# A change to a kernel

A Trainium2 kernel in Tile. Each change is traced through the code before it is run; then its result is given, and at the end why.

## The inputs

From the reference program:

~~~python
D_MODEL = 1024
BATCH = 1
SEQ = 512
DEPTH = 2
HEAD_DIM = 64
HEADS_PER_GROUP = 4
GROUP_WIDTH = HEADS_PER_GROUP * HEAD_DIM
N_MIXERS = 4
D_MIX = N_MIXERS * GROUP_WIDTH
MLA_Q_RANK = 192
MLA_KV_RANK = 128
MLA_NOPE_DIM = HEAD_DIM
MLA_ROPE_DIM = 32
MLA_V_DIM = HEAD_DIM
ROPE_THETA = 10000.0
Q_BLOCK = 128
MOBA_BLOCK = 256
MOBA_TOPK = 3
MOBA_Q_CHUNK = 32
CONV_WIDTH = 31
NUM_BUCKETS = 32
MAX_DISTANCE = 1024
NORM_EPS = 1e-6
COLS_MLA = MLA_Q_RANK + MLA_KV_RANK + MLA_ROPE_DIM
COLS_SB = 3 * GROUP_WIDTH
COLS_MOBA = 3 * GROUP_WIDTH
COLS_CONV = 2 * GROUP_WIDTH
COLS_GATE = D_MIX
D_IN_PROJ = COLS_MLA + COLS_SB + COLS_MOBA + COLS_CONV + COLS_GATE
SPLITS = [COLS_MLA, COLS_MLA + COLS_SB, COLS_MLA + COLS_SB + COLS_MOBA,
          COLS_MLA + COLS_SB + COLS_MOBA + COLS_CONV]
kernel_name = "hymba_mla_stickbreak_moba_conformer"
_drawn_inputs = setup_inputs
def setup_inputs(seed: int = 0) -> dict:
    key = jax.random.key(seed)
    ks = jax.random.split(key, 16)
    f32 = jnp.float32
    def nrm(k, shape, fan_in):
        return jax.random.normal(k, shape, f32) * (fan_in ** -0.5)
    def gain(k, shape):
        return 1.0 + 0.05 * jax.random.normal(k, shape, f32)
    return {
        "x": jax.random.normal(ks[0], (BATCH, SEQ, D_MODEL), f32),
        "pre_norm_g": gain(ks[1], (DEPTH, D_MODEL)),
        "w_in": nrm(ks[2], (DEPTH, D_MODEL, D_IN_PROJ), D_MODEL),
        "mla_q_norm_g": gain(ks[3], (DEPTH, MLA_Q_RANK)),
        "mla_w_uq": nrm(ks[4], (DEPTH, MLA_Q_RANK, HEADS_PER_GROUP * (MLA_NOPE_DIM + MLA_ROPE_DIM)), MLA_Q_RANK),
        "mla_kv_norm_g": gain(ks[5], (DEPTH, MLA_KV_RANK)),
        "mla_w_ukv": nrm(ks[6], (DEPTH, MLA_KV_RANK, HEADS_PER_GROUP * (MLA_NOPE_DIM + MLA_V_DIM)), MLA_KV_RANK),
        "rel_bias": 0.2 * jax.random.normal(ks[7], (NUM_BUCKETS, HEADS_PER_GROUP), f32),
        "conv_dw_w": nrm(ks[8], (DEPTH, CONV_WIDTH, GROUP_WIDTH), CONV_WIDTH),
        "conv_dw_b": 0.02 * jax.random.normal(ks[9], (DEPTH, GROUP_WIDTH), f32),
        "conv_ln_g": gain(ks[10], (DEPTH, GROUP_WIDTH)),
        "conv_ln_b": 0.02 * jax.random.normal(ks[11], (DEPTH, GROUP_WIDTH), f32),
        "conv_pw_w": nrm(ks[12], (DEPTH, GROUP_WIDTH, GROUP_WIDTH), GROUP_WIDTH),
        "conv_pw_b": 0.02 * jax.random.normal(ks[13], (DEPTH, GROUP_WIDTH), f32),
        "w_out": nrm(ks[14], (DEPTH, D_MIX, D_MODEL), D_MIX),
        "post_norm_g": gain(ks[15], (DEPTH, D_MODEL)),
    }
def setup_inputs(seed=0):
    import zlib
    import numpy as np
    out = dict(_drawn_inputs(seed))
    spreads = {}
    factors = {'mla_q_norm_g': 6.989,
     'mla_kv_norm_g': 3.938,
     'conv_ln_b': 3.807,
     'conv_dw_b': 2.779,
     'conv_pw_b': 3.793}
    for name, (base, spread) in spreads.items():
        noise = np.random.default_rng([zlib.crc32(name.encode()), seed]).standard_normal(out[name].shape)
        drawn = base * np.exp(spread * noise) if base else spread * noise
        out[name] = __import__('jax').numpy.asarray(drawn.astype(out[name].dtype))
    for name, factor in factors.items():
        out[name] = (out[name] * factor).astype(out[name].dtype)
    return out
~~~

## The kernel

This version passes the check below. Parts that the changes do not touch are left out, as marked.

~~~python
import math
from contextlib import ExitStack
import numpy as np
import concourse.bass as bass
import concourse.tile as tile
from concourse import mybir
from concourse._compat import with_exitstack
F32 = mybir.dt.float32
F32R = mybir.dt.float32r
BF16 = mybir.dt.bfloat16
AF = mybir.ActivationFunctionType
ALU = mybir.AluOpType
AX = mybir.AxisListType
PSUM = bass.MemoryType.PSUM
P = 128
S = 512
D = 1024
NT = S // P
KT = D // P
DEPTH = 2
NH = 4
HD = 64
GW = NH * HD
QR = 192
KVR = 128
RD = 32
CW = 31
NB = 32
MAXD = 1024
EPS = 1e-6
RSD = 1.0 / math.sqrt(D)
NEG = -1.0e30
C_SB = QR + KVR + RD
C_MOBA = C_SB + 3 * GW
C_CONV = C_MOBA + 3 * GW
C_GATE = C_CONV + 2 * GW
CHUNKS = {n: C_SB + i * GW for i, n in enumerate(("vC", "vB", "cg", "ca", "g3", "g0", "m0", "m1", "g2", "b0", "b1", "g1"))}
KORDER = (6, 7, 0, 1, 4, 5, 2, 3)
V_QG = 0
V_KVG = 2
V_DW = 3
V_DWB = V_DW + 2 * CW
V_LNG = V_DWB + 2
V_LNB = V_LNG + 2
V_PWB = V_LNB + 2
V_N = V_PWB + 2
K_TAB = 0
K_CK = K_TAB + 2 * S
K_SK = K_CK + NT * RD
K_N = K_SK + NT * RD
BW = S + P
NPB = 3 * (NT - 1) + NT
PVSEQ = ((0, 0), (0, 2), (0, 3), (1, 3), (1, 2), (1, 1), (1, 0), (0, 1))
FORDER = ('vC', 'cg', 'ca', 'g0', 'm0', 'm1', 'g2', 'b0', 'g3', 'b1', 'vB', 'g1')
WORDER = FORDER[:1] + ("uq", "uq2", "ukv") + FORDER[1:-1] + ("pw",) + FORDER[-1:]
FLAST = int(FORDER[-1][1])
AORDER = (('mla', 0), ('mla', 1), ('moba', 0), ('moba', 1), ('sb', 0), ('sb', 1))
LAG = 330
LAG0 = 110
DMA_RAMP = 800.0
CONV_NS = 205000.0
TAP_LATE = 40
TAP_EARLY = 100
SPARE = 2000.0
XW = (None, ('T1', 1), ('vC', 1), ('vC', 2))
WARM_AT = 9000
BPN = 360.0
FBS = 1
SPARE0 = 1500.0
PR = {'low0': 60, 'low': 60, 'hs': 50, 'lat': 50, 'ev': 50, 'vev': 60, 'va': 65, 'cq': 40, 'q': 35, 'cn': -40, 'pw': -5, 'pv': 12, 'ys': 85, 'ye': 70, 'xn': 20, 'xs': 10, 'bd': -40, 'pre': 70, 'u0': 0, 'u1': 0, 'u2': 21, 'u3': 1}
BANKS = {"acc": 6, "sc": 2}
ENGINE = {"dvx": "dve", "plm": "pool"}
PORT = ("dvx", "pool")
WT = {'pe': 0.078, 'dve': 0.691, 'act': 0.0, 'pool': 0.094, 'sp': 0.496}
class Buf:
    def __init__(self, ap, tag, idx, at):
        self.ap, self.tag, self.idx, self.at, self.uses, self.also = ap, tag, idx, at, 1, None
class Flow:
    def __init__(self):
        self.clock, self.tasks, self.n, self.table, self.dma, self.ring, self.ev, self.free = {}, [], 0, None, 0.0, 0.0, {}, {}
        self.port = []
    def start(self, q):
        t = max(self.clock.get(ENGINE.get(q[0], q[0]), 0.0), q[2])
        if q[0] in PORT:
            for a, b in self.port:
                if a < t + q[1] and t < b:
                    t = b
        return t
    def spawn(self, prio, gen):
        task = [prio, self.n, gen, None]
        self.n += 1
        self.tasks.append(task)
        self.tasks.sort(key=lambda a: a[:2])
        self.resume(task, None)
    def resume(self, task, v):
        try:
            task[3] = task[2].send(v)
        except StopIteration:
            self.tasks.remove(task)
    def run(self):
        while self.tasks:
            best = None
            for task in self.tasks:
                q = task[3]
                if callable(q):
                    v = q()
                    if v is not None:
                        best = None
                        self.resume(task, v)
                        break
                    continue
                if isinstance(q, list):
                    q = min(q, key=lambda a: self.start(a) + a[1] + a[5])
                start = self.start(q)
                swap = 1283.0 if len(q) > 3 and q[3] and q[3] != self.table else 0.0
                key = start + WT[ENGINE.get(q[0], q[0])] * (q[4] if len(q) > 4 and q[4] is not None else task[0]) + swap * 0.5
                if best is None or key < best[0]:
                    best = (key, start + swap, task, q)
            else:
                if best is None:
                    raise RuntimeError("no task can go on")
                _, start, task, q = best
                end = self.clock[ENGINE.get(q[0], q[0])] = start + q[1]
                if q[0] in PORT:
                    self.port = sorted(self.port + [(start, end)])[-24:]
                if len(q) > 3 and q[3]:
                    self.table = q[3]
                end += self.lag()
                self.resume(task, (q[0], end) if isinstance(task[3], list) else end)
    def lag(self):
        return LAG if ("h", 0, 0) in self.ev else LAG0
    def wait(self, *names):
        return (yield lambda: max(self.ev[n] for n in names) if all(n in self.ev for n in names) else None)
    def mark(self, name, t):
        self.ev[name] = t
    def landed(self, t, nbytes):
        self.ring = max(self.ring, t) + 460.0
        self.dma = max(self.dma, self.ring + 650.0) + nbytes / BPN
        return self.dma + 1000.0
    def slot(self, *tags):
        def pick():
            c = [(self.free[tag][i][0], tag, i) for tag in tags for i in range(len(self.free[tag]))]
            if not c:
                return None
            _, tag, i = min(c)
            at, idx = self.free[tag].pop(i)
            return tag, idx, at
        return (yield pick)
    def drop(self, buf, t):
        buf.at = max(buf.at, t)
        buf.uses -= 1
        if buf.uses == 0:
            self.free[buf.tag].append((buf.at, buf.idx))
            if buf.also:
                self.drop(buf.also, buf.at)
def pe(n):
    return max(107, 3 + n / 2.255)
def pe32(n):
    return n / 0.6
def act(n):
    return 60 + 0.85 * n
def acta(n):
    return 180 + 0.85 * n
def dve(n):
    return 69 + 1.04 * n
def dve2(n):
    return 130 + 0.52 * n
def pool(n):
    return 150 + 2.1 * n
@with_exitstack
def trunk(ctx, tc, x, pre_g, w_in, w_sm, vecs, w_out, post_g, rel_bias, consts, onehot, out):
    nc = tc.nc
    V, A, G, PE = nc.vector, nc.scalar, nc.gpsimd, nc.tensor
    pEng, aEng, vEng, xEng, gEng, mEng, sEng = "pe", "act", "dve", "dvx", "pool", "plm", "sp"
    fl = Flow()
    spawn, wait, mark, drop = fl.spawn, fl.wait, fl.mark, fl.drop
    cp = ctx.enter_context(tc.tile_pool(name="cp", bufs=1))
    big = ctx.enter_context(tc.tile_pool(name="big", bufs=1))
    ap = ctx.enter_context(tc.tile_pool(name="ap", bufs=1))
    sm = ctx.enter_context(tc.tile_pool(name="sm", bufs=1))
    ps = ctx.enter_context(tc.tile_pool(name="ps", bufs=1, space=PSUM))
    dr = ctx.enter_context(tc.tile_pool(name="dr", bufs=1, space=bass.MemoryType.DRAM))
    RING = {"qk": (S, 12), "v": (NT * 2 * GW, 2), "sg": (S, 4), "yt": (256, 4), "zb": (S + 1, 2), "ob": (S, 2),
# ... lines 184 to 190 left out
    def take(tag, name, n=None, dt=F32, uses=1):
        tag, idx, at = yield from fl.slot(*((tag,) if isinstance(tag, str) else tag))
        if tag in BANKS:
            t = ps.tile([P, 512], F32, name=name, tag=f"{tag}{idx}", bufs=1)
        else:
            t = ap.tile([P, RING[tag][0]], dt, name=name, tag=f"{tag}_{idx}", bufs=1)
        b = Buf(t if n is None else t[:, :n], tag, idx, at)
        b.uses = uses
        return b
    def small(tag, n=1, bufs=8):
        if n <= 8:
            tag, bufs = "s8", 12
        return sm.tile([P, n], F32, name=tag, tag=tag, bufs=bufs)
    def load(dst, src, ready, nbytes):
        t = yield sEng, 60, ready
        nc.sync.dma_start(dst, src)
        return fl.landed(t, nbytes)
    cst = cp.tile([P, K_N], F32, name="cst")
    ident = cp.tile([P, P], F32, name="ident")
# ... lines 210 to 212 left out
    x1 = dr.tile([S, D], F32, name="x1")
    scratch = dr.tile([P, NH, BW], F32, name="scratch")
    vec = [cp.tile([P, V_N], F32, name=f"vec{l}", tag=f"vec{l}") for l in range(DEPTH)]
    mhalf = cp.tile([P, 8], F32, name="mhalf")
    sqf = cp.tile([P, NT, 3], F32, name="sqf")
    sqb = cp.tile([P, NT, 5], F32, name="sqb")
    sst = [cp.tile([P, NT, 5], F32, name=f"ss{l}", tag=f"ss{l}") for l in range(DEPTH)]
    mask = cp.tile([P, S + 1], F32, name="mask")
    hs = [big.tile([P, KT, S], F32R, name=n, tag=n, bufs=1) for n in ("hH", "hL")]
    ys = [big.tile([P, KT, S], F32R, name=n, tag=n, bufs=1) for n in ("yH", "yL")]
    def setup():
# ... lines 224 to 226 left out
        G.affine_select(out=ident, in_=ident, pattern=[[-1, P]], compare_op=ALU.not_equal, fill=1.0, base=0, channel_multiplier=1)
        mark("id", t)
        t = yield mEng, 70, 0
        G.memset(mhalf, -0.5)
        t = yield mEng, 70, 0
        G.memset(sqf, EPS)
        t = yield mEng, 70, 0
        G.memset(sqb, EPS)
        for l in range(DEPTH):
            t = yield mEng, 70, 0
            G.memset(sst[l], EPS)
        t = yield mEng, 800, 0
        G.memset(mask, 0.0)
        t = yield mEng, 420, t
        G.affine_select(out=mask[:, S - P :], in_=mask[:, S - P :], pattern=[[-1, P + 1]], compare_op=ALU.is_ge,
                        fill=NEG, base=0, channel_multiplier=1)
        mark("mask", t)
    def first_table():
        w = small("w0")
        t = yield vEng, 70, 0
        V.memset(w, 0.0)
        t = yield aEng, 200, t, "sig"
        A.activation(w, w, AF.Sigmoid)
    def load_consts():
        yield from wait("go")
        t = yield from load(cst, consts, 0, 128 * K_N * 4)
        mark("cst", t)
        for l in range(DEPTH):
            t = yield from load(vec[l], vecs[l], 0, 128 * V_N * 4)
            mark(("vec", l), t)
    def rsq(ss, n, inv, t):
        v, r = small(f"v{n}", n, 4), small(f"r{n}", n, 6)
        t = yield xEng, 70, t
        V.tensor_scalar(v, ss, inv, EPS, ALU.mult, ALU.add)
        t = yield gEng, 630, t
        G.tensor_tensor(r, v, mhalf[:, :n], ALU.pow)
        return r, t
    def either(n, t):
        busy = any(("cx", l, 0) in fl.ev and ("ca", l, 1) not in fl.ev for l in range(DEPTH))
        e, t = yield [(xEng, dve(n), t, None, None, SPARE0 if ("h", 0, NT - 1) not in fl.ev else SPARE if busy else 300.0), (gEng, pool(n), t, None, None, 0.0)]
        return (V if e == xEng else G), t
    units, w1h = {}, {}
    def feeder():
        yield lambda: fl.ev.get("x0")
        for key, src, n, nu, nk, w1 in feed:
            for kq in range(nu):
                raw = yield from take(("w", "v") if key == (0, "T1") else "raw", "raw", nk * n)
                src_ = src[:, kq * nk * n : (kq + 1) * nk * n]
                t = yield from load(raw.ap, src_, raw.at, 128 * nk * n * 4)
                mark(("raw", key, kq), (raw, t))
                if key == (0, "T1") and kq == 0:
                    fl.dma += DMA_RAMP
                if key == (0, "vC") and kq == 3:
                    mark("go", t)
# ... lines 281 to 309 left out
    def low_part(key, i, raw, r3, h, lo, n, t, b):
        e, t = yield from either(n, t)
        e.tensor_tensor(lo, r3, h.bitcast(F32), ALU.subtract)
        drop(raw, t)
        units[key, i] = (h, lo, t, b)
    def unit(key, i):
        return (yield lambda: units.get((key, i)))
    def weight(key, k):
        h, lo, t, b = yield from unit(key, k // 2)
        return h[:, k % 2, :], lo[:, k % 2, :], t, b
    def split(dh, dl, src, n, t, eng=None):
        t = yield aEng, act(n), t
        A.copy(dh, src)
        if eng is gEng:
            e, t = yield from either(n, t)
            e.tensor_tensor(dl, src, dh.bitcast(F32), ALU.subtract)
        else:
            t = yield vEng, dve(n), t
            V.tensor_tensor(dl, src, dh.bitcast(F32), ALU.subtract)
        return t
    def build_bias():
        yield from wait("go")
        rb = small("rb", NH)
        rr = cp.tile([2 * NB, NH], F32R, name="rr")
# ... lines 334 to 339 left out
        t0 = yield xEng, 70, t0
        V.tensor_copy(rr, rb[: 2 * NB, :])
        t0 = yield xEng, 70, t0
        V.tensor_tensor(rr[NB:, :], rb[NB : 2 * NB, :], rr[NB:, :].bitcast(F32), ALU.subtract)
        t1 = yield xEng, dve2(S), max(t1, oh.at)
# ... lines 345 to 365 left out
    def load_bias(h):
        b = yield from take("bias", f"bias{h}")
        t0 = yield from wait("bias")
        src = bass.AP(scratch.tensor, scratch.offset + h * BW + P - 1, [[NH * BW - 1, P], [1, S]])
        b.at = yield from load(b.ap, src, max(t0, b.at), 128 * S * 4)
        return b
    def warm_zero():
        z = yield from take("bias", "warm", 192)
        t = yield mEng, 100, 0
        G.memset(z.ap, 0.0)
        mark("z", (z, t))
# ... lines 377 to 390 left out
    def gains(l):
        b = yield from take("v", "g2")
        g2 = b.ap.rearrange("p (a d) -> p a d", a=2)
        t = yield from load(g2[:, 0, :], post_g[l : l + 1, :].to_broadcast([P, D]), b.at, P * D * 4)
        if l < DEPTH - 1:
            t = yield from load(g2[:, 1, :], pre_g[l + 1 : l + 2, :].to_broadcast([P, D]), b.at, P * D * 4)
        mark(("g2", l + 1), (b, g2, t))
        b.uses = 1 if l == DEPTH - 1 else 5
    def load_x(l, t):
        b = yield from take("pt", "xt", D)
        b.at = yield from load(b.ap, (x if l == 0 else x1)[t * P : (t + 1) * P, :], b.at, P * D * 4)
        mark(f"x{t}", b.at)
        return b
    def rms(ss, ready):
        s1, r = small("s1"), small("r1")
        t = yield vEng, 75, max(ready)
        V.tensor_reduce(s1, ss, AX.X, ALU.add)
        t = yield gEng, 630, t
        G.tensor_tensor(r, s1, mhalf[:, :1], ALU.pow)
        return r, t
    def square(src, dst, t):
        jk = yield from take("ob", "jk", 256)
        t = yield aEng, acta(256), max(t, jk.at)
        A.activation(jk.ap, src, AF.Square, scale=RSD, accum_out=dst)
        drop(jk, t)
        return t
    def first_gain():
        ones = yield from take("yt", "ones", P)
        t0 = yield vEng, 70, 0
        V.memset(ones.ap[:1, :], 1.0)
        g = yield from take("w", "g0", D)
        g.at = yield from load(g.ap[:1, :], pre_g[0:1, :], 0, 4096)
# ... lines 423 to 433 left out
        xt = yield from load_x(0, t)
        jk = yield from take("ob", "jk")
        jk2 = jk.ap.bitcast(BF16)
        ts = yield aEng, acta(512), max(xt.at, jk.at)
        A.activation(jk2[:, :512], xt.ap[:, :512], AF.Square, scale=RSD, accum_out=sqf[:, t, 0:1])
        td = yield xEng, dve(512), max(xt.at, jk.at)
        V.tensor_tensor_reduce(jk2[:, 512:], xt.ap[:, 512:], xt.ap[:, 512:], 1.0 / D, 0.0, ALU.mult, ALU.add, sqf[:, t, 1:2])
        drop(jk, max(ts, td))
        r, tr_ = yield from rms(sqf[:, t, :], [ts, td])
        n = 4 if t == 0 else 2
        xt.uses = n
# ... lines 445 to 453 left out
    def h_done(l, t, a, te):
        mark(("h", l, t, a), te)
        if ("h", l, t, 1 - a) in fl.ev:
            mark(("h", l, t), te)
    def boundary(l, t):
        xt, sq = yield lambda: fl.ev.get(("x", l, t))
        r, tr_ = yield from rms(sqb[:, t, :], sq)
        gb, g2, tg = yield lambda: fl.ev.get(("g2", l))
        for a in range(2):
            h = yield from take("ob", "h")
            c = slice(a * 512, a * 512 + 512)
            tt = yield xEng, 663, max(tr_, tg, h.at)
            V.scalar_tensor_tensor(h.ap, xt.ap[:, c], r[:, 0:1], g2[:, 1, c], ALU.mult, ALU.mult)
            yield from flip_h(l, t, a, h, h.ap, tt)
        drop(gb, tt)
        drop(xt, tt)
    def flip_h(l, t, a, h, hp, tt, nb=4):
        tr = yield from take("acc", "tr", nb * P)
        tr3 = tr.ap.rearrange("p (b c) -> p b c", b=nb)
        mark("flip", tt)
        for b in range(nb):
            tp = yield pEng, 107, max(tt, tr.at)
            PE.transpose(tr3[:, b, :], hp[:, b * P : (b + 1) * P], ident)
        drop(h, tp)
        sl = (slice(None), slice(a * nb, a * nb + nb), slice(t * P, (t + 1) * P))
        spawn(PR["hs"] + (0 if l else FBS) * t, h_split(l, t, a, nb, sl, tr3, tr, tp))
    def h_split(l, t, a, nb, sl, tr3, tr, tp):
        te = yield aEng, act(nb * P), tp
        A.copy(hs[0][sl], tr3)
        mark(("hH", l, t, a), te)
        te = yield vEng, dve(nb * P), te
# ... lines 485 to 492 left out
    def first_latents():
        yield from wait(("hH", 0, 0, 0))
        a = yield from take("acc", "lat")
        o = a.ap[:, :C_SB]
        for n, (x_, k) in enumerate([(x_, k) for q in range(4) for x_ in range(2) for k in (2 * q, 2 * q + 1)]):
            th = yield from wait((("hH", "hL")[x_], 0, 0, k // 2))
            wh, tw = yield lambda: w1h.get(k)
            te = yield pEng, pe(C_SB), max(th, tw, a.at)
            PE.matmul(o, hs[x_][:, k, :P], wh, start=n == 0, stop=False)
        spawn(PR["low0"], first_low(a, o))
    def first_low(a, o):
        for k in range(KT):
            wh, wl, tw, b = yield from unit((0, "T1"), k)
            te = yield pEng, pe(C_SB), tw
            PE.matmul(o, hs[0][:, k, :P], wl, start=False, stop=k == KT - 1)
        spawn(PR["lat"], latent_norm(0, 0, a, te))
    def tok_mm(o, wf, l, t, r, last):
        tc_ = slice(t * P, (t + 1) * P)
        for k in range(KT):
            th = yield from wait(("h", l, t, k // 4))
            wh, wl, tw, b = yield from wf(k)
            for i, (a, w) in enumerate(((hs[0], wh), (hs[0], wl), (hs[1], wh))):
                te = yield pEng, pe(wh.shape[-1]), max(th, tw, r)
                PE.matmul(o, a[:, k, tc_], w, start=k == 0 and i == 0, stop=k == KT - 1 and i == 2)
            last(k, b, te)
        return te
    def latents(l, t):
        yield from wait(("h", l, t))
        a = yield from take("acc", "lat")
        o = a.ap[:, :C_SB]
        def wf(k):
            return (yield from unit((l, "T1"), k))
        def last(k, b, te):
            if t == NT - 1:
                drop(b[0], te)
                drop(b[1], te)
        te = yield from tok_mm(o, wf, l, t, a.at, last)
        spawn(PR["lat"], latent_norm(l, t, a, te))
# ... lines 531 to 534 left out
        t0 = yield aEng, act(C_SB), max(te, zb.at)
        A.copy(z, a.ap[:, :C_SB])
        drop(a, t0)
        ss = small("ssl", 2)
        jk = yield from take("yt", "jk", QR)
        t1 = yield aEng, acta(QR), max(t0, jk.at)
        A.activation(jk.ap, z[:, :QR], AF.Square, accum_out=ss[:, 0:1], scale=1.0 / math.sqrt(QR))
        t1 = yield aEng, acta(KVR), t0
        A.activation(jk.ap[:, :KVR], z[:, QR + RD :], AF.Square, accum_out=ss[:, 1:2], scale=1.0 / math.sqrt(KVR))
        drop(jk, t1)
        t2 = small("kr", 2 * RD, 2)
        kr = z[:, QR : QR + RD]
        tcs = yield from wait("cst")
        t0 = max(t0, tcs)
        td = yield xEng, 100, t0
        V.tensor_tensor(t2[:, :RD], kr, ck[:, t, :], ALU.mult)
        td = yield xEng, 85, t0
        V.tensor_tensor(t2[:, RD : RD + 16], kr[:, 16:], sk[:, t, 0:16], ALU.mult)
        td = yield xEng, 85, t0
        V.tensor_tensor(t2[:, RD + 16 :], kr[:, :16], sk[:, t, 16:], ALU.mult)
        r, t1 = yield from rsq(ss, 2, 1.0, t1)
        td = yield xEng, 100, td
        V.tensor_tensor(kr, t2[:, :RD], t2[:, RD:], ALU.add)
        td = yield xEng, dve2(QR), t1
        V.tensor_scalar(z[:, :QR], z[:, :QR], r[:, 0:1], None, ALU.mult)
        td = yield xEng, dve2(KVR), t1
# ... lines 561 to 580 left out
    def v_chunk(l, c):
# ... lines 582 to 585 left out
        for u in range(2):
            yield from wait(("h", l, 2 * u, 0))
            a = yield from take("acc", "acc")
            for t in (2 * u, 2 * u + 1):
                def last(k, b, te):
                    if t == NT - 1:
                        drop(b, te)
                te = yield from tok_mm(a.ap[:, (t % 2) * GW : (t % 2 + 1) * GW], lambda k: weight((l, c), k), l, t, max(a.at, v.at), last)
            spawn(PR["vev"], v_evac(l, c, u, a, v4, te))
    def v_evac(l, c, u, a, v4, te):
        o4 = a.ap.rearrange("p (t h d) -> p t h d", t=2, h=NH)
        d4 = v4[:, 2 * u : 2 * u + 2]
        t_ = yield from split(d4[..., :HD], d4[..., HD:], o4, S, te)
        drop(a, t_)
        mark(("v", l, c, 2 * u), t_)
        mark(("v", l, c, 2 * u + 1), t_)
    def mla_prep(l):
# ... lines 603 to 618 left out
        c0H, c0L, c1, cvH, cvL = [b.ap for b in cq[:5]]
        def q_chunk(unit_, part, last):
            tq = yield from wait(*[("cq", l, j) for j in range(3)])
            wh, wl, tw, wb = yield from unit((l, unit_), 0)
# ... lines 623 to 662 left out
        a, te = yield from q_chunk("uq", 0, False)
# ... lines 664 to 680 left out
    qk = {}
# ... lines 682 to 697 left out
    def k_rope(l, h, k_, krb):
        t = yield from wait(("kr", l))
        t = yield from load(k_.ap[HD : HD + RD, :], krb.ap[HD : HD + RD, :], max(t, k_.at), RD * S * 4)
        drop(krb, t)
        mark(("k2", l, h), t)
        yield from ready(l, h)
    def q_nope(l, two, a, te):
        for i, (h, q, k_) in enumerate(two):
            t = yield aEng, act(S), max(te, q.at)
            A.activation(q.ap[:HD, :], a.ap[i * HD : (i + 1) * HD, :], AF.Copy, scale=sc_a)
            mark(("q", l, h), t)
            if i:
                drop(a, t)
            yield from ready(l, h)
    def q_rope(l, a, te):
        raw = yield from take("ob", "rraw")
        t0 = yield aEng, act(S), max(te, raw.at)
# ... lines 715 to 724 left out
        e, t2 = yield from either(S, t2)
# ... lines 726 to 730 left out
    def q_place(l, h, q):
        r, t = yield lambda: fl.ev.get(("rope", l))
        t = yield from load(q.ap[HD : HD + RD, :], r.ap[h * RD : (h + 1) * RD, :], max(t, q.at), RD * S * 4)
        drop(r, t)
        mark(("q2", l, h), t)
        yield from ready(l, h)
    def ready(l, h):
        names = [(n, l, h) for n in ("q", "q2", "k", "k2")]
        if all(n in fl.ev for n in names):
            mark(("qk", l, "mla", h), max(fl.ev[n] for n in names))
        return
        yield
# ... lines 743 to 745 left out
        def pre(m):
            for i in range(2 + 2 * m):
                bufs.append((yield from take("qk", f"{c}{2 * m + i}", None, F32R, uses=4)))
# ... lines 749 to 782 left out
        def evac(m, a, te):
            t = yield aEng, act(S), max(te, res[m].at), "sig"
            A.activation(res[m].ap, a.ap, AF.Sigmoid)
            t = yield vEng, dve(S), t
            V.tensor_tensor(res[m].ap, a.ap, res[m].ap, ALU.mult)
            drop(a, t)
            mark(("sg", l, g, m), t)
# ... lines 790 to 797 left out
        def evac(m, a, te):
            b = cx[l, m]
            t = yield aEng, act(S), max(te, b.at), "sig"
            A.activation(b.ap[:, CW - 1 :], a.ap, AF.Sigmoid)
            drop(a, t)
            mark(("cg", l, m), t)
        yield from feat_chunk(l, "cg", evac)
    def ca_chunk(l):
        def evac(m, a, te):
            x_ = cx[l, m].ap[:, CW - 1 :]
            tg = yield from wait(("cg", l, m))
            t = yield vEng, dve(S), max(te, tg)
            V.tensor_tensor(x_, a.ap, x_, ALU.mult)
            drop(a, t)
            mark(("cx", l, m), t)
        yield from feat_chunk(l, "ca", evac)
    def taps(l):
        t0 = yield from wait(("vec", l), ("cx", l, 0), ("cx", l, 1))
# ... lines 816 to 834 left out
    def conv_norm(l):
        t0 = yield from wait(("ca", l, 0), ("ca", l, 1))
# ... lines 837 to 859 left out
        td = yield xEng, 70, td
        V.tensor_copy(vr, mv3[:, :, 1])
        rr, tr_ = yield from rsq(vr, NT, 1.0, td)
# ... lines 863 to 877 left out
        for m in range(2):
            tr, te = trs[m]
            yn = yield from take("zb", "yn", S)
            ty = yield vEng, dve(S), max(te, yn.at)
            V.tensor_scalar(yn.ap, tr.ap, vc[:, V_LNG + m : V_LNG + m + 1], vc[:, V_LNB + m : V_LNB + m + 1], ALU.mult, ALU.add)
            drop(tr, ty)
            sy = yield from take("p", "sy")
            ta = yield aEng, act(S), max(ty, sy.at), "sig"
            A.activation(sy.ap, yn.ap, AF.Sigmoid)
            td = yield xEng, dve(S), ta
            V.tensor_tensor(sy.ap, yn.ap, sy.ap, ALU.mult)
            drop(yn, td)
            c = yield from take("ca", f"cs{m}", None, F32R, uses=2)
            c2 = yield from take("cx", f"cl{m}", S, F32R, uses=2)
            td = yield from split(c.ap, c2.ap, sy.ap, S, max(td, c.at, c2.at), gEng)
            drop(sy, td)
            cs.append(c)
            cl.append(c2)
            tc2.append(td)
        wh, wl, tp, wb = yield from unit((l, "pw"), 0)
        for m in range(2):
            a = yield from take("acc", "acc")
            for k in range(2):
                cs_ = slice(m * P, (m + 1) * P)
                for i, (w, c) in enumerate(((wh, cs[k]), (wh, cl[k]), (wl, cs[k]))):
                    te = yield pEng, pe(S), max(tc2[k], tp, a.at)
                    PE.matmul(a.ap, w[:, k, cs_], c.ap, start=k == 0 and i == 0, stop=k == 1 and i == 2)
                drop(cs[k], te)
                drop(cl[k], te)
            spawn(PR["pw"], pw_evac(l, m, a, te))
        drop(wb, te)
    def pw_evac(l, m, a, te):
        ts = yield from wait(("sg", l, 3, m))
        g = sg[l, 3][m]
        for u in range(2):
            c = slice(u * 256, u * 256 + 256)
            yt = yield from take("yt", "yt")
            t = yield vEng, dve(256) + 60, max(te, ts, yt.at)
            V.scalar_tensor_tensor(yt.ap, a.ap[:, c], vec[l][:, V_PWB + m : V_PWB + m + 1], g.ap[:, c], ALU.add, ALU.mult)
            drop(g, t)
            if u:
                drop(a, t)
            t2 = yield from split(ys[0][:, 6 + m, c], ys[1][:, 6 + m, c], yt.ap, 256, t, gEng)
            drop(yt, t2)
            mark(("y", l, 6 + m, u), t2)
    def y_split(l, g, hp, pr, yt, ty):
        ts = yield from wait(("sg", l, g, hp))
        s = sg[l, g][hp]
        cols = slice(pr * 256, pr * 256 + 256)
        e, t = yield from either(256, max(ts, ty))
        e.tensor_tensor(yt.ap, yt.ap, s.ap[:, cols], ALU.mult)
        drop(s, t)
        k = 2 * g + hp
        t = yield from split(ys[0][:, k, cols], ys[1][:, k, cols], yt.ap, 256, t, gEng)
        drop(yt, t)
        mark(("y", l, k, pr), t)
    GRP = {"mla": 0, "sb": 1, "moba": 2}
    VN = {"mla": "vA", "sb": "vB", "moba": "vC"}
    def attention(l):
        tm = yield from wait("mask")
        for kind, hp in AORDER:
            bias = None
            if kind == "moba":
                bias = []
                for hh in range(2):
                    b = yield from load_bias(hp * 2 + hh)
                    b.uses = 4
                    bias.append(b)
            yt = []
            for hh in range(2):
                h = hp * 2 + hh
                t0 = yield from wait(("qk", l, kind, h))
                pt, st = [], {}
                for _ in range(2):
                    pt.append((yield from take("pt", "pt", None, F32R)))
                for i in range(NT):
                    spawn(PR["u%d" % i], unit_task(l, kind, h, i, pt, bias, max(t0, tm), st))
                spawn(PR["pv"], pv_task(l, kind, hp, hh, pt, st, yt))
    def unit_task(l, kind, h, i, pt, bias, t0, st):
        wd = (i + 1) * P
        sc = yield from take("sc", "sc")
        cq = slice(i * P, (i + 1) * P)
        if kind == "mla":
            q, k_ = bufs = qk[l, kind, h]
            te = yield pEng, pe32(wd), max(t0, sc.at)
            PE.matmul(sc.ap[:, :wd], q.ap[: HD + RD, cq], k_.ap[: HD + RD, :wd], start=True, stop=True)
        else:
            q, k_, kl = bufs = qk[l, kind, h]
            for i_, w in enumerate((k_, kl)):
                te = yield pEng, pe(wd), max(t0, sc.at)
# ... lines 968 to 970 left out
        if kind == "sb":
            dg = slice(wd - P, wd)
            te = yield vEng, dve(P), te
            V.tensor_tensor(sc.ap[:, dg], sc.ap[:, dg], mask[:, S + 1 - P :], ALU.add)
            p = yield from take("p", "p")
            c = yield from take("zb", "cs")
            t1 = yield aEng, act(wd), max(te, c.at), "sig"
            A.activation(c.ap[:, :wd], sc.ap[:, :wd], AF.Sigmoid, scale=-1.0)
            tg = yield mEng, 40, c.at
            G.memset(c.ap[:, wd : wd + 1], 1.0)
            t2 = yield aEng, act(wd), max(te, p.at), "sig"
            A.activation(p.ap[:, :wd], sc.ap[:, :wd], AF.Sigmoid)
            drop(sc, t2)
            t = yield xEng, 66 + 2.08 * wd, t1
            rev = c.ap[:, 0:wd][:, ::-1]
            V.tensor_tensor_scan(rev, rev, rev, 1.0, ALU.mult, ALU.bypass)
            e, t = yield from either(wd, max(t, t2, tg))
            e.tensor_tensor(p.ap[:, :wd], p.ap[:, :wd], c.ap[:, 1 : wd + 1], ALU.mult)
            drop(c, t)
        else:
            nm = small("nm")
            src = yield from take("zb", "zb")
            b = bias[h % 2] if bias else None
            t = yield vEng, dve(wd) + 80, max(te, src.at, b.at if b else 0)
            V.tensor_tensor_reduce(src.ap[:, :wd], sc.ap[:, :wd], b.ap[:, S - wd :] if b else mask[:, S - wd : S], -1.0, 3.0e38,
                                   ALU.add, ALU.min, nm)
            if b:
                drop(b, t)
            drop(sc, t)
            ls, r = small("ls"), small("rl")
            p = yield from take("p", "p")
            t = yield aEng, acta(wd) + 100, max(t, p.at), "exp"
            A.activation(p.ap[:, :wd], src.ap[:, :wd], AF.Exp, bias=nm[:, 0:1], scale=-1.0, accum_out=ls)
            drop(src, t)
            t = yield vEng, 75, t
            V.reciprocal(r, ls)
            t = yield aEng, act(wd) + 110, t
# ... lines 1008 to 1017 left out
        st[i] = t
    def pv_task(l, kind, hp, hh, pt, st, yt):
        t0 = yield lambda: max(st.values()) if len(st) == NT else None
        vn = VN[kind]
        tv = yield from wait(*[("v", l, vn, j) for j in range(NT)])
        pv = yield from take("acc", "pv")
        v, v4 = vb[l, vn]
        te = yield pEng, 1175, max(t0, tv, pv.at)
        for i, j in PVSEQ:
            lhs = v4[:, j, hp * 2 + hh, : (HD if i else P)]
            PE.matmul(pv.ap[: (HD if i else P), j * P :], lhs, pt[i].ap[:, 4 * j * P : (3 * j + NT) * P],
                      start=not i and not j, stop=(i, j) == PVSEQ[-1])
        for b in pt:
            drop(b, te)
        drop(v, te)
        ob = yield from take("ob", "ob")
        t = yield aEng, act(S), max(te, ob.at)
        A.copy(ob.ap[:HD, :], pv.ap[HD:, :])
        for u in range(2):
            c = slice(u * 256, u * 256 + 256)
            if not hh:
                yt.append((yield from take("yt", "yt")))
            t = yield vEng, dve(256), max(t, yt[u].at)
            V.tensor_tensor(yt[u].ap[hh * HD : (hh + 1) * HD, :], pv.ap[:HD, c], ob.ap[:HD, c], ALU.add)
            if hh:
                spawn(PR["ys"], y_split(l, GRP[kind], hp, u, yt[u], t))
        drop(pv, t)
        drop(ob, t)
    yr = {}
    def out_mm(o, l, q, ki, t, r, first, stop):
        k = KORDER[ki]
        ty = yield from wait(("y", l, k, t // 2))
        wh, wl, tw, b = yield from weight((l, f"O{q}"), ki)
        tc_ = slice(t * P, (t + 1) * P)
        for i, (a, w) in enumerate(((ys[0], wh), (ys[0], wl), (ys[1], wh))):
            te = yield pEng, pe(256), max(ty, tw, r)
            PE.matmul(o, a[:, k, tc_], w, start=first and i == 0, stop=stop and i == 2)
        return te, b
    def out_outer(l):
        aa = {}
        for span in (range(6), range(6, KT)):
            for q in range(2):
                for ki in span:
                    for t in range(NT):
                        if (q, t // 2) not in aa:
                            aa[q, t // 2] = yield from take("acc", "acc")
                        a = aa[q, t // 2]
                        te, b = yield from out_mm(a.ap[:, (t % 2) * 256 : (t % 2 + 1) * 256], l, q, ki, t, a.at,
                                                  ki == 0 and t % 2 == 0, ki == KT - 1 and t % 2 == 1)
                    drop(b, te)
                if span[-1] == KT - 1:
                    for u in range(2):
                        spawn(PR["ye"], y_evac(l, q, u, aa[q, u], te))
    def out_half(l, q, u):
        a = yield from take("acc", "acc")
        for t in (2 * u, 2 * u + 1):
            for ki in range(KT):
                te, b = yield from out_mm(a.ap[:, (t % 2) * 256 : (t % 2 + 1) * 256], l, q, ki, t, a.at, ki == 0, ki == KT - 1)
                if t == NT - 1:
                    drop(b, te)
        spawn(PR["ye"], y_evac(l, q, u, a, te))
    def y_evac(l, q, u, a, te):
        y = yield from take("qk", f"yr{q}{u}", uses=2)
        yr[l, q, u] = y
        t0 = yield aEng, act(S), max(te, y.at)
        A.copy(y.ap, a.ap)
        drop(a, t0)
        for t in (2 * u, 2 * u + 1):
            ts = yield from square(y.ap[:, (t % 2) * 256 : (t % 2 + 1) * 256], sst[l][:, t, q : q + 1], t0)
        gb, g2, tg = yield lambda: fl.ev.get(("g2", l + 1))
        y2 = y.ap.rearrange("p (t c) -> p t c", t=2)
        t = yield gEng, pool(S), max(ts, tg)
        G.tensor_tensor(y2, y2, g2[:, 0, q * 256 : (q + 1) * 256].unsqueeze(1).to_broadcast([P, 2, 256]), ALU.mult)
        mark(("yr", l, q, u), t)
    def out_last(l, t):
        xt = yield from load_x(l, t)
        a = yield from take("acc", "acc", 256)
        for ki in range(KT):
            te, b = yield from out_mm(a.ap, l, 3, ki, t, a.at, ki == 0, ki == KT - 1)
            if t == NT - 1:
                drop(b, te)
        spawn(PR["xn"] - 4 * t * (l == DEPTH - 1), x_new(l, t, a, xt, te))
    def x_new(l, t, a, xt, te):
        ss = sst[l]
        gb, g2, tg = yield lambda: fl.ev.get(("g2", l + 1))
        yl = yield from take("yt", "yl")
        t1 = yield from square(a.ap, ss[:, t, 3:4], te)
        ty = yield from wait(*[("yr", l, q, t // 2) for q in range(3)])
        r, tr_ = yield from rms(ss[:, t, :], [t1, ty])
        t2 = yield vEng, dve(256), max(t1, yl.at, tg)
        V.tensor_tensor(yl.ap, a.ap, g2[:, 0, 768:], ALU.mult)
        drop(a, t2)
        if t == NT - 1:
            drop(gb, t2)
        t1 = tr_
        last = l == DEPTH - 1
        sq = []
        xt.uses = 1 if last else 2
        for q in range(4):
            c = slice(q * 256, (q + 1) * 256)
            p_ = yr[l, q, t // 2].ap[:, (t % 2) * 256 : (t % 2 + 1) * 256] if q < 3 else yl.ap
            t3 = yield xEng, dve(256) + 61, max(t1, t2, ty, xt.at)
            V.scalar_tensor_tensor(xt.ap[:, c], p_, r[:, 0:1], xt.ap[:, c], ALU.mult, ALU.add)
            drop(yr[l, q, t // 2] if q < 3 else yl, t3)
            if last and (q % 2 or t == NT - 1 and q == 2):
                c = slice((q - (q < 2 or t < NT - 1)) * 256, (q + 1) * 256)
                td = yield from load(out[t * P : (t + 1) * P, c], xt.ap[:, c], t3, P * S * 4)
            elif not last:
                spawn(PR["xs"], x_square(l + 1, t, q, xt, t3, sq))
        if not last:
            td = yield from load(x1[t * P : (t + 1) * P, :], xt.ap, t3, P * D * 4)
        drop(xt, td)
    def x_square(l, t, q, xt, t3, sq):
        ts = yield from square(xt.ap[:, q * 256 : (q + 1) * 256], sqb[:, t, q : q + 1], t3)
        sq.append(ts)
        if len(sq) == 4:
            mark(("x", l, t), (xt, sq))
    def filler(l):
        for c in FORDER:
            if c[0] == "v":
                yield from v_chunk(l, c)
            elif c[0] == "g":
                yield from gate_chunk(l, int(c[1]))
            elif c == "cg":
                yield from cg_chunk(l)
            elif c == "ca":
                yield from ca_chunk(l)
            else:
                yield from qk_chunk(l, c)
        yield from out_outer(l)
        for u in range(2):
            yield from out_half(l, 2, u)
            for t in (2 * u, 2 * u + 1):
                yield from out_last(l, t)
    def layer(l):
        spawn(150, taps(l))
        for t in range(NT):
            spawn(PR["bd"] + (1 if l else FBS) * t, boundary(l, t) if l else first_boundary(t))
        def pre():
            if not l:
                yield from first_latents()
            for t in range(int(l == 0), NT):
                yield from latents(l, t)
            yield from mla_prep(l)
        spawn(PR["pre"], pre())
        spawn(0, attention(l))
        spawn(300, filler(l))
        yield from wait(("v", l, "vB", 0))
        yield from gains(l)
    feed = []
    wsl = {"uq": (0, GW), "uq2": (2 * GW, P), "ukv": (2 * GW + 2 * P, GW), "pw": (4 * GW + 2 * P, GW)}
    for l in range(DEPTH):
        feed.append(((l, "T1"), w_in[l][:, : KT * C_SB], C_SB, KT // (1 + (l == 0)), 1 + (l == 0), True))
        for c in WORDER:
            if c in wsl:
                c0, n = wsl[c]
# ... lines 1174 to 1178 left out
    def layers():
        for l in range(DEPTH):
            if l:
                yield from wait(("sg", l - 1, FLAST, 1))
            spawn(0, layer(l))
# ... lines 1184 to 1195 left out
def _constants():
# ... lines 1197 to 1205 left out
    for i, a in enumerate((cos2, sin2)):
        c[:, K_TAB + i * S : K_TAB + (i + 1) * S] = np.tile(a.T, (NH, 1)) * s
# ... lines 1208 to 1216 left out
def kernel(x, pre_norm_g, w_in, mla_q_norm_g, mla_w_uq, mla_kv_norm_g, mla_w_ukv, rel_bias,
# ... lines 1218 to 1220 left out
    f = np.float32
    arr = lambda a: np.ascontiguousarray(np.asarray(a))
    uq = np.asarray(mla_w_uq).reshape(DEPTH, QR, NH, HD + RD)
    uq = np.concatenate([a.reshape(DEPTH, QR, -1) for a in (uq[..., HD:], uq[..., :HD])], -1)
    ukv = np.asarray(mla_w_ukv).reshape(DEPTH, KVR, NH, 2, HD).transpose(0, 1, 3, 2, 4).reshape(DEPTH, KVR, 2 * GW)
    uq = np.concatenate([uq, uq[:, P:]], 1).reshape(DEPTH, 2, P, 3 * P).transpose(0, 2, 1, 3)
    uq = [uq[..., : 2 * P], uq[..., 2 * P :]]
    pw = np.asarray(conv_pw_w).reshape(DEPTH, 2, P, GW).transpose(0, 2, 1, 3)
    wsm = np.concatenate([a.reshape(DEPTH, P, -1) for a in (*uq, ukv, pw)], -1)
    vecs = np.zeros((DEPTH, P, V_N), f)
    qg = np.asarray(mla_q_norm_g)
    vecs[:, :, V_QG] = qg[:, :P]
    vecs[:, : QR - P, V_QG + 1] = qg[:, P:]
    vecs[:, :, V_KVG] = np.asarray(mla_kv_norm_g)
    dw = np.asarray(conv_dw_w).reshape(DEPTH, CW, 2, P)
    vecs[:, :, V_DW : V_DW + 2 * CW] = dw.transpose(0, 3, 2, 1).reshape(DEPTH, P, 2 * CW)
    for c0, a in ((V_DWB, conv_dw_b), (V_LNG, conv_ln_g), (V_LNB, conv_ln_b), (V_PWB, conv_pw_b)):
        vecs[:, :, c0 : c0 + 2] = np.asarray(a).reshape(DEPTH, 2, P).transpose(0, 2, 1)
    consts, onehot = _constants()
    wi = np.asarray(w_in)
    grp = lambda c0: wi[:, :, c0 : c0 + GW]
    cols = {"cg": grp(C_CONV + GW), "ca": grp(C_CONV), "vC": grp(C_MOBA + 2 * GW), "vB": grp(C_SB + 2 * GW)}
    cols.update({f"g{g}": grp(C_GATE + g * GW) for g in range(4)})
# ... lines 1244 to 1246 left out
    parts = [np.concatenate([wi[:, :, :QR], wi[:, :, QR + KVR : C_SB], wi[:, :, QR : QR + KVR]], -1)] + [cols[c] for c in CHUNKS]
    lay = lambda a: a.reshape(DEPTH, KT, P, -1).transpose(0, 2, 1, 3).reshape(DEPTH, P, -1)
    win = np.concatenate([lay(p) for p in parts], -1)
    wo = np.asarray(w_out).reshape(DEPTH, KT, P, D)[:, list(KORDER)]
    wout = wo.reshape(DEPTH, KT, P, 4, 256).transpose(0, 2, 3, 1, 4).reshape(DEPTH, P, -1)
    ins = {
        "x": arr(x).reshape(S, D), "pre_g": arr(pre_norm_g), "w_in": arr(win), "w_sm": arr(wsm),
# ... lines 1254 to 1258 left out
    for name, a in ins.items():
        arrays[f"in_{name}_dram"] = a
        args.append(nc.dram_tensor(f"in_{name}_dram", a.shape, mybir.dt.from_np(a.dtype), kind="ExternalInput").ap())
    o = nc.dram_tensor("out_0_dram", (S, D), F32, kind="ExternalOutput").ap()
# ... lines 1263 to 1267 left out
~~~

## The check

Each version is built for the chip and then run in the instruction-level simulator with its race detector on. The run must end, and the outputs must be finite and agree with the reference within bounds. A version can fail by a data race, a semaphore race, a deadlock, NaN or inf, wrong values, a read of memory that it has not written, or a refusal by the build. The simulator fills memory that was never written with NaN and refuses most reads of bytes that still belong to an earlier tile. Tile gives a tile its slot at its first write; tiles of one tag take their slots in the order in which the code first writes them, while other ready work may be reordered; a deadlock over slots is found when the kernel is built.

## Change 1, to the kernel above

~~~diff
--- before.py
+++ after.py
@@ -52,7 +52,7 @@
 NPB = 3 * (NT - 1) + NT
 PVSEQ = ((0, 0), (0, 2), (0, 3), (1, 3), (1, 2), (1, 1), (1, 0), (0, 1))
 FORDER = ('vC', 'cg', 'ca', 'g0', 'm0', 'm1', 'g2', 'b0', 'g3', 'b1', 'vB', 'g1')
-WORDER = FORDER[:1] + ("uq", "uq2", "ukv") + FORDER[1:-1] + ("pw",) + FORDER[-1:]
+WORDER = FORDER[:2] + ("uq", "uq2", "ukv") + FORDER[2:-1] + ("pw",) + FORDER[-1:]
 FLAST = int(FORDER[-1][1])
 AORDER = (('mla', 0), ('mla', 1), ('moba', 0), ('moba', 1), ('sb', 0), ('sb', 1))
 LAG = 330
@@ -1077,17 +1077,23 @@
                     drop(b, te)
         spawn(PR["ye"], y_evac(l, q, u, a, te))
     def y_evac(l, q, u, a, te):
-        y = yield from take("qk", f"yr{q}{u}", uses=2)
+        if l == DEPTH - 1 and u:
+            if q == 0:
+                yr[l, "z"] = yield from take("v", "yz", uses=2)
+            y = yield lambda: yr.get((l, "z"))
+            yv = y.ap.rearrange("p (t c) -> p t c", t=2)[:, :, q * 256 : (q + 1) * 256]
+        else:
+            y = yield from take("qk", f"yr{q}{u}", uses=2)
+            yv = y.ap.rearrange("p (t c) -> p t c", t=2)
         yr[l, q, u] = y
         t0 = yield aEng, act(S), max(te, y.at)
-        A.copy(y.ap, a.ap)
+        A.copy(yv, a.ap.rearrange("p (t c) -> p t c", t=2))
         drop(a, t0)
         for t in (2 * u, 2 * u + 1):
-            ts = yield from square(y.ap[:, (t % 2) * 256 : (t % 2 + 1) * 256], sst[l][:, t, q : q + 1], t0)
+            ts = yield from square(yv[:, t % 2, :], sst[l][:, t, q : q + 1], t0)
         gb, g2, tg = yield lambda: fl.ev.get(("g2", l + 1))
-        y2 = y.ap.rearrange("p (t c) -> p t c", t=2)
         t = yield gEng, pool(S), max(ts, tg)
-        G.tensor_tensor(y2, y2, g2[:, 0, q * 256 : (q + 1) * 256].unsqueeze(1).to_broadcast([P, 2, 256]), ALU.mult)
+        G.tensor_tensor(yv, yv, g2[:, 0, q * 256 : (q + 1) * 256].unsqueeze(1).to_broadcast([P, 2, 256]), ALU.mult)
         mark(("yr", l, q, u), t)
     def out_last(l, t):
         xt = yield from load_x(l, t)
@@ -1100,27 +1106,44 @@
     def x_new(l, t, a, xt, te):
         ss = sst[l]
         gb, g2, tg = yield lambda: fl.ev.get(("g2", l + 1))
-        yl = yield from take("yt", "yl")
-        t1 = yield from square(a.ap, ss[:, t, 3:4], te)
+        last = l == DEPTH - 1
+        whole = last and t >= 2
+        if whole:
+            yz = yield lambda: yr.get((l, "z"))
+            row = yz.ap.rearrange("p (t c) -> p t c", t=2)[:, t % 2, :]
+        else:
+            yl = yield from take("yt", "yl")
         ty = yield from wait(*[("yr", l, q, t // 2) for q in range(3)])
-        r, tr_ = yield from rms(ss[:, t, :], [t1, ty])
-        t2 = yield vEng, dve(256), max(t1, yl.at, tg)
-        V.tensor_tensor(yl.ap, a.ap, g2[:, 0, 768:], ALU.mult)
+        s1, r = small("s1"), small("r1")
+        t0 = yield vEng, 75, ty
+        V.tensor_reduce(s1, ss[:, t, :4], AX.X, ALU.add)
+        t1 = yield from square(a.ap, ss[:, t, 4:5], te)
+        tr_ = yield gEng, 630, max(t0, t1)
+        G.scalar_tensor_tensor(r, ss[:, t, 4:5], s1[:, 0:1], mhalf[:, :1], ALU.add, ALU.pow)
+        t2 = yield vEng, dve(256), max(te, tg, 0 if whole else yl.at)
+        V.tensor_tensor(row[:, 768:] if whole else yl.ap, a.ap, g2[:, 0, 768:], ALU.mult)
         drop(a, t2)
         if t == NT - 1:
             drop(gb, t2)
         t1 = tr_
-        last = l == DEPTH - 1
         sq = []
         xt.uses = 1 if last else 2
+        if whole:
+            for c in (slice(0, 768), slice(768, D)):
+                t3 = yield xEng, dve(c.stop - c.start) + 61, max(t1, t2, ty, xt.at)
+                V.scalar_tensor_tensor(xt.ap[:, c], row[:, c], r[:, 0:1], xt.ap[:, c], ALU.mult, ALU.add)
+                td = yield from load(out[t * P : (t + 1) * P, c], xt.ap[:, c], t3, P * S * 4)
+            drop(yz, t3)
+            drop(xt, td)
+            return
         for q in range(4):
             c = slice(q * 256, (q + 1) * 256)
             p_ = yr[l, q, t // 2].ap[:, (t % 2) * 256 : (t % 2 + 1) * 256] if q < 3 else yl.ap
             t3 = yield xEng, dve(256) + 61, max(t1, t2, ty, xt.at)
             V.scalar_tensor_tensor(xt.ap[:, c], p_, r[:, 0:1], xt.ap[:, c], ALU.mult, ALU.add)
             drop(yr[l, q, t // 2] if q < 3 else yl, t3)
-            if last and (q % 2 or t == NT - 1 and q == 2):
-                c = slice((q - (q < 2 or t < NT - 1)) * 256, (q + 1) * 256)
+            if last and q % 2:
+                c = slice((q - 1) * 256, (q + 1) * 256)
                 td = yield from load(out[t * P : (t + 1) * P, c], xt.ap[:, c], t3, P * S * 4)
             elif not last:
                 spawn(PR["xs"], x_square(l + 1, t, q, xt, t3, sq))
~~~

### Trace

1. The hunks in order.
 - `WORDER`: "cg" is fed before "uq", "uq2", "ukv". This touches the order of the weight loads.
 - `y_evac`: for the last layer and u=1 the three quarters share one tile `yz` of tag "v", stored under `yr[l, "z"]`, uses=2. A view `yv` replaces `y.ap` and `y2` in the copy, the squares and the gain product.
 - `x_new`, statistics: the sum is taken over `ss[:, t, :4]`, the last square goes to column 4, and `G.scalar_tensor_tensor` forms r.
 - `x_new`, `whole` branch (last layer, t>=2): products go into `row`, two updates (768 and 256 columns), two stores, drops, return.
 - `x_new`, old loop: the store condition loses its NT-1 case.

2. Does the new `WORDER` still hold every key once? `FORDER[:2]` is vC, cg. Then come uq, uq2, ukv, then `FORDER[2:-1]` = ca … vB, then pw and g1. That is 12 + 4 keys, as before. "go" is marked at `(0, "vC")`, kq 3, still fed before cg. The offsets come from `wsl` or a lookup by name, not from position. The loop's remainder (1174 to 1178) is left out.

3. Can feeding cg earlier close a cycle over weight slots? The consumer of cg is `filler`, right after vC. `cg_chunk` needs h, "acc" banks and the cx buffers. In layer 0 nothing of uq is needed for those. In layer 1 conv(0), an earlier user of the cx slots, had its last weight "pw" of layer 0 fed long before. So cg is consumed without uq, and uq follows. The slot counts of "w" and "raw" are in left-out lines 184 to 190. No dependence of cg on uq appears in the printed lines.

4. Space for `yz`: `RING` has "v": (NT * 2 * GW, 2) = 2048 floats and two slots, so no bytes are added. `rearrange("p (t c) -> p t c", t=2)` gives c = 1024. Quarter q takes q*256..(q+1)*256 for q 0, 1, 2, and `row[:, 768:]` the rest. The four column ranges tile the row without overlap.

5. Who holds the two "v" slots at that time? Layer 1 takes vC, vA, vB, then `gains(1)` after ("v", 1, "vB", 0), then yz. The four mla heads free vA and the moba heads free vC. `gains` takes one of these. vB is dropped by `pv_task` of the sb heads. `y_evac(1, 0, 1)` is spawned only in the second span of `out_outer`, after q=0's ki 6, 7, which are `KORDER` entries 2, 3, the sb rows. Those `y` marks come after the sb `pv_task` calls, so vB is dropped or about to be. Is g2(1) still in a slot? It has 5 uses: four boundaries and x_new t=3 of layer 0, all before layer 1's attention. Two live tiles, g2(2) and yz, fit two slots in either order of taking, and neither take needs the other's release.

6. Quarters q=1 and q=2 with u=1: `y = yield lambda: yr.get((l, "z"))`. Only q=0 takes the tile, and its task is spawned unconditionally before q=1's. The q=2 task comes from `out_half(l, 2, 1)`, later. A pending lambda is polled until the key exists. The first write of yz is emitted after `slot` handed it out, which happens after vB's last access was emitted, so the order of first writes on that tag agrees with the releases.

7. Uses: yz has 2. `drop(yz, t3)` runs once for t=2 and once for t=3. For u=0 the buffers keep uses=2 and t=0, 1 drop each once. `gb` is dropped at t=3 before the branch returns, and its uses is 1. xt.uses = 1 and `drop(xt, td)` precedes `return`. All counts come to zero.

8. Are all bytes of `row` written before they are read? For t=2: `ty` waits for ("yr", 1, 0..2, 1), each marked after the Pool product over `yv`, both rows. The 768-wide update is thus emitted after the three products, and the last quarter's `V.tensor_tensor(row[:, 768:] …)` precedes both updates. Tile orders them by the tile's accesses. `yl` is referenced only when `whole` is false, `row` only when it is true; `0 if whole else yl.at` is lazy.

9. Statistics. `sst` is memset to EPS over 5 columns. Layer 0 or 1, token block t: columns 0, 1, 2 get squares with scale RSD; column 3 is now never written by a square and stays EPS; column 4 gets the square of `a`. s1 = q0+q1+q2+EPS. Then (column 4 + s1) pow -0.5 is the same quantity as the old sum of five. If the accumulator output added rather than overwrote, only another EPS of 1e-6 would enter. The `ty` wait precedes the emission of the reduce, so Tile sees the squares as earlier writers, rather than the reverse.

10. Is the Pool instruction legal? Its operands are `ss[:, t, 4:5]`, `s1`, `mhalf[:, :1]`, all F32 in SBUF with 128 partitions and one column, so no PSUM operand reaches GpSimd. Pow on Pool is already used with `tensor_tensor`. Whether the builder accepts the three-operand form with pow there is not shown; the Trainium skill does not say. All inputs lie in the same partitions, so the warning on Q7 cores reading another core's partitions does not bite.

11. Tag "s8", 12 slots: s1 is now alive across the last square, and r's first write comes after it. A cycle here would need all twelve slots of the tag to be held at once by tiles still live, s1 among them. The square needs only an "ob" slot and one ScalarE step. At most four `x_new` and four `boundary` tasks (two tiles each) and a few latents compete, and their tiles are short-lived. A cycle is conceivable but not indicated.

12. PSUM: `a` is read by ScalarE's square and VectorE's product, and t2 no longer carries t1 in the model. The model's times are not semaphores. "Tile: the PSUM page" of the Trainium skill warns that two readers of one bank collide, and both accesses name the same tile, which Tile tracks and serialises. `drop(a, t2)` follows both emissions, so a later tile on that bank is ordered behind both.

13. Outputs. For t=0, 1, q=1 stores 0:512 and q=3 stores 512:1024. For t=2, 3 the stores are 0:768 and 768:1024. Full coverage, no overlap. In layer 0, `last and q % 2` is false and the elif spawns the four `x_square` calls, with x1 stored after the loop as before. The copy `A.copy(yv, a.ap.rearrange(...))` has shapes [P, 2, 256] on both sides.

14. Weighing: every count, column and wait closes. The riskiest new access is the wide read `row[:, 0:768]`, closed by `ty = yield from wait(*[("yr", l, q, t // 2) for q in range(3)])`. What remains open is the Pool form of the scalar-tensor-tensor instruction and, less so, the unseen slot counts under the new weight order. The forecast is a pass.

Verdict before the run: it passes the check (chance of passing: 80 in 100).

### Result

The version was refused by the build.

~~~text
ValueError: I-3324: Engine Pool is invalid for TensorScalarPtr instruction. Must be DVE. A scalar_tensor_tensor runs only on the Vector engine (DVE), and the compiler refuses the program. Use nc.vector.scalar_tensor_tensor
  line 1218, in trunk: fl.run()
  line 129, in run: self.resume(task, (q[0], end) if isinstance(task[3], list) else end)
  line 97, in resume: task[3] = task[2].send(v)
  line 1122, in x_new: G.scalar_tensor_tensor(r, ss[:, t, 4:5], s1[:, 0:1], mhalf[:, :1], ALU.add, ALU.pow)
~~~

## Trying a fix

The message refuses one instruction by its engine: a `scalar_tensor_tensor` was issued on Pool, and that form is accepted only on DVE. The innermost line is 1122 in `x_new`, `G.scalar_tensor_tensor(r, ss[:, t, 4:5], s1[:, 0:1], mhalf[:, :1], ALU.add, ALU.pow)`; lines 129 and 97 only resume that task. `G` is `nc.gpsimd`. The change replaced the call of `rms`, whose Pool step was a `tensor_tensor` with pow, by this fused add and pow. Step 10 left its legality open. A repair has to add column 4 to the early sum `s1` and then raise it to -0.5. Vector can do the add and Pool the pow, as in `rms`, so pow stays on its proven engine. Every other printed `scalar_tensor_tensor` is issued through `V`.

~~~diff
--- before.py
+++ after.py
@@ -1119,6 +1119,8 @@
         V.tensor_reduce(s1, ss[:, t, :4], AX.X, ALU.add)
         t1 = yield from square(a.ap, ss[:, t, 4:5], te)
-        tr_ = yield gEng, 630, max(t0, t1)
-        G.scalar_tensor_tensor(r, ss[:, t, 4:5], s1[:, 0:1], mhalf[:, :1], ALU.add, ALU.pow)
+        t1 = yield vEng, 70, max(t0, t1)
+        V.tensor_tensor(s1, s1, ss[:, t, 4:5], ALU.add)
+        tr_ = yield gEng, 630, t1
+        G.tensor_tensor(r, s1, mhalf[:, :1], ALU.pow)
         t2 = yield vEng, dve(256), max(te, tg, 0 if whole else yl.at)
         V.tensor_tensor(row[:, 768:] if whole else yl.ap, a.ap, g2[:, 0, 768:], ALU.mult)
~~~

Both new instructions use forms that the kernel already issues on those engines. Columns 0 to 3 and then column 4 enter the sum once each, so the value is that of the old five-column sum. No tile is added, since `s1` is updated in place. Its slot stays in use until the Pool pow has read it. What remains is a slot fault hidden by the refusal, in the weight order or in tag "v"; the printed counts speak against it. Chance of passing: 85 in 100.

The patched version passed the check.

The patched version passed the check, though it was not run on a chip. The patch cures the fault and keeps the early sum apart from the last square. It gives up only the fused add and pow, for one more Vector instruction. "A repair has to" is too strong: `rms` over all five columns would also serve. "The printed counts speak against it" holds for the two slots of tag "v", though the lines that take vA, vB and vC are left out, and not for the weight slots, whose counts are left out.

## Why change 1 failed

The rule that decides the case comes from the build's message alone: a `scalar_tensor_tensor` runs only on the Vector engine. Shapes, dtypes and memory play no part in it, and neither does `ALU.pow`. Before the change these lines called `rms`, which gives the sum to Vector and the power to Pool as a plain `tensor_tensor`, so the refused pair of instruction and engine did not arise.

The trace in hindsight. Step 10 reached the right line. It checked memory, dtype and partitions, noted that pow on Pool is already used with `tensor_tensor`, and left open whether the builder accepts the three-operand form. Step 14 kept the form open but named the wide read of `row` as the riskiest new access, and the forecast gave 80 for a pass. The fault lies in that weighing. The printed code gave a warning, though no proof: `boundary`, `pw_evac` and the updates in `x_new` all issue `V.scalar_tensor_tensor`, and the tasks that may go to Pool through `either` carry only `tensor_tensor` in the printed lines.

Step 12 garbles its reference: the collision warning belongs to the Trainium skill's page "PSUM — Partial Sum Buffer". Step 5 counts vA as a holder of a "v" slot, but the lines of `mla_prep` that would take it are left out, as are lines 582 to 585 of `v_chunk`, which would take vC and vB. The sums in steps 4 and 13 recount correctly, and so does the sum in step 9 except for its aside: an accumulator output that added would bring one more EPS into each of the four squared columns, not one in all. The pass of the patched version bears out the shared tile `yz`, the split statistics, the wide update and the new `WORDER` together, in the simulator only.

To carry over. When a change puts an instruction on an engine where the kernel has not used that instruction, check the pair of instruction and engine itself. Here `pow` on Pool through `tensor_tensor` said nothing about `scalar_tensor_tensor`, which the build accepts only on the Vector engine.
